# A change to a kernel

A Trainium2 kernel in raw Bass. Each change is traced through the code before it is run; then its result is given, and at the end why.

## The inputs

From the reference program:

~~~python
D_MODEL = 1024
BATCH = 1
SEQ = 512
DEPTH = 1
CHUNK = 64
Q_BLOCK = 128
ROPE_THETA = 500000.0
EPS = 1e-6
NEG = -1e30
MLA_HEADS = 8
MLA_Q_LORA = 384
MLA_KV_LORA = 256
MLA_NOPE = 64
MLA_ROPE = 32
MLA_V = 64
DSA_HEADS = 8
DSA_HEAD_DIM = 64
DSA_ROT = DSA_HEAD_DIM // 4
IDX_HEADS = 8
IDX_DIM = 64
IDX_ROT = IDX_DIM // 4
DSA_TOPK_MAX = 256
N_GROUPS = 8
EXPERTS_PER_GROUP = 4
N_EXPERTS = N_GROUPS * EXPERTS_PER_GROUP
EXPERT_FF = 256
TOPK_IN_GROUP = 2
IN_SIZES = (
    MLA_Q_LORA,
    MLA_KV_LORA,
    MLA_ROPE,
    DSA_HEADS * DSA_HEAD_DIM,
    DSA_HEADS * DSA_HEAD_DIM,
    DSA_HEADS * DSA_HEAD_DIM,
    IDX_HEADS * IDX_DIM,
    IDX_DIM,
    IDX_HEADS,
    D_MODEL,
    D_MODEL,
)
IN_WIDTH = sum(IN_SIZES)
N_META = 16
CONV_WIDTH = D_MODEL
CONV_KERNEL = 31
RWKV_HEAD = 64
RWKV_HEADS = D_MODEL // RWKV_HEAD
RWKV_WIDTH = RWKV_HEADS * RWKV_HEAD
DECAY_LORA = 64
ICLR_LORA = 64
GATE_LORA = 160
D_FF = 2816
FFN_KERNEL = 3
ALPHA = (2.0 * DEPTH) ** 0.25
def setup_inputs(seed=0):
    out = dict(first_inputs(seed))
    for name, value in second_inputs(seed + 1).items():
        if name != "x":
            out[name + "_2"] = value
    return out
def setup_inputs(seed=0):
    import zlib
    import numpy as np
    out = dict(_drawn_inputs(seed))
    spreads = {}
    factors = {'mla_q_norm_g': 2.944, 'b_router_group': 2.857, 'b_router_expert': 3.609}
    for name, (base, spread) in spreads.items():
        noise = np.random.default_rng([zlib.crc32(name.encode()), seed]).standard_normal(out[name].shape)
        drawn = base * np.exp(spread * noise) if base else spread * noise
        out[name] = __import__('jax').numpy.asarray(drawn.astype(out[name].dtype))
    for name, factor in factors.items():
        out[name] = (out[name] * factor).astype(out[name].dtype)
    return out
~~~

## The kernel

This version passes the check below. Parts that the changes do not touch are left out, as marked.

~~~python
import itertools
from contextlib import ExitStack
import numpy as np
import concourse.bass as bass
from concourse import mybir
F32 = mybir.dt.float32
F32R = mybir.dt.float32r
ALU = mybir.AluOpType
ACT = mybir.ActivationFunctionType
AX = mybir.AxisListType.X
P = 128
D = 1024
KD = D // P
T1 = 512
META = 16
# ... lines 16 to 27 left out
N_EXP, FF = 32, 256
# ... lines 29 to 31 left out
NF = D_FF // P
# ... lines 33 to 48 left out
PAIRS = N_EXP // 2
SLOTS = P // 2
# ... lines 51 to 57 stand in the diff
    ("ln_in_g", 8), ("ln_in_b", 8), ("b_gate", 16), ("conv_dw", 8 * TAPS), ("conv_dw_b", 8),
    ("conv_ln_g", 8), ("conv_ln_b", 8), ("mu", 27), ("w0", 8), ("a0", 8), ("k_k", 8), ("k_a", 8),
# ... lines 60 to 79 left out
C1, N1 = offsets(CONST1)
# ... lines 81 to 85 left out
def shape_constants():
# ... lines 87 to 98 left out
    def rotation(starts, rot):
        half = rot // 2
# ... lines 101 to 209 left out
def program(nc, x_t, slabs, moe_units, params_d, router_bias, const0, const1, const2, meta_rows, final_row, out):
    top = ExitStack()
    with top:
        count = [0]
        first_sems = []
        def sem(name, first=None):
            count[0] += 1
            if first is None:
                return top.enter_context(nc.semaphore(name))
            first_sems.append(nc.alloc_semaphore(name=name))
            return first_sems[-1]
        def sbt(ctx, name, shape, dt=F32):
            return ctx.enter_context(nc.sbuf_tensor(name, shape, dt))
# ... lines 223 to 241 left out
        def k0(name, n=P, at=0):
            return c0[:, C0[name] + at:C0[name] + at + n]
# ... lines 244 to 254 left out
        def load_slabs(sp, name=None):
# ... lines 256 to 335 left out
        class Operand:
# ... lines 337 to 346 left out
            def act(self, act, first=0, end=None):
                for k in range(first, end or self.kt):
# ... lines 349 to 351 left out
                    scaling, func, gain, bias = self.finish
# ... lines 353 to 457 left out
        def normalize(tag, src, dst, kt, t, mean, gain, bias=None, eps=EPS_RMS, func=None, sent=None, left=None, enter=None, split=None):
            centre = bias is not None
            summed, centred, squared, sq_used, rooted, scaled = norm_sems
            b_ = {id(s): norm_base[i] for i, s in enumerate(norm_sems)}
# ... lines 462 to 464 left out
            with ExitStack() as ctx:
                sq = [sbt(ctx, f"{tag}_sq{i}", [P, t]) for i in range(4)]
                std = sbt(ctx, tag + "_std", [P, t])
                rstd = left or sbt(ctx, tag + "_rstd", [P, t])
                with block() as b:
# ... lines 470 to 495 left out
                    def _(act):
# ... lines 497 to 511 left out
                        nc.scalar.activation(fold(std[:, :], t), A(1, t), ACT.Sqrt,
                                             bias=k0("eps", 1, eps)).then_inc(rooted, 1)
# ... lines 514 to 542 left out
                    if sent:
                        @b.sync
                        def _(sp):
                            done, stored, to = sent
                            for k in range(kt):
                                sp.wait_ge(done, k + 1)
                                sp.dma_start(to[:, k, :], dst(k)).then_inc(stored, 16)
# ... lines 550 to 554 left out
        class RunningNorm:
# ... lines 556 to 588 left out
            def pe_end(self, pe):
# ... lines 590 to 596 left out
                self.pe_total(1, self.sq[3], False).then_inc(running["totalled"], 1)
# ... lines 598 to 601 left out
            def dve_tile(self, dve, i, evicted):
                tt, stt = nc.vector.tensor_tensor, nc.vector.scalar_tensor_tensor
                x, t, S, Q, sq = self.x, self.t, self.S, self.Q, self.sq
# ... lines 605 to 625 left out
                if i == 4:
                    add(4)
                    self.wait(dve, "squared", 2)
                    tt(Q, sq[0], sq[1], ALU.add).then_inc(running["q_used"], 2)
                for k in {4: (2, 3), 5: (4,), 6: (5, 6)}.get(i, ()):
# ... lines 631 to 637 left out
                    tt(Q, Q, sq[k % 4], ALU.add).then_inc(running["q_used"], 1)
# ... lines 639 to 667 left out
            def act_tile(self, act, i):
                for k in range(4) if i == 3 else range(i, i + 1) if i > 3 else ():
# ... lines 670 to 672 left out
                    nc.scalar.activation(self.sq[k % 4], self.x(k), ACT.Square).then_inc(running["squared"], 1)
            def act_end(self, act):
                W, n = self.W, self.n
                self.wait(act, "var_made", 1)
                nc.scalar.activation(self.small[3][0:W, 0:n], self.small[2][0:W, 0:n], ACT.Sqrt,
                                     bias=k0("eps", 1, self.eps)[0:W, :]).then_inc(running["rooted"], 1)
        loaded, h_turned = sem("inputs_loaded"), sem("h_turned")
        gain_in = sem("ent_gain_in")
        v_back = [sem("v_back_first"), sem("v_back_rest")]
        def first_block(first, xt, meta_t):
            with ExitStack() as c1x:
                c1_at = -(-nc.sbuf_base // 32) * 32
                c1 = sbt(c1x, "c1", [P, N1])
                def k1(name, n=P, at=0):
# ... lines 687 to 690 left out
                def load(sp):
                    sp.dma_start(c0[:, :], const0).then_inc(c0_here, 16)
                    for k in range(KD):
                        sp.dma_start(xt[:, k, :], x_t[:, k, :]).then_inc(x_here[k], 16)
                    sp.dma_start(par[:, :], params_d).then_inc(loaded, 16)
                    load_slabs(sp)
                    sp.dma_start(c1[:, :], const1).then_inc(c1_here, 16)
                    sp.wait_ge(loaded, 16)
                def arrived(eng, k):
                    if k == 0:
# ... lines 701 to 706 stand in the diff
                    in_w = Weights(in_ctx, "in", side="right")
# ... lines 708 to 720 stand in the diff
            first_slabs = w.ahead("conv_in")
            came = [sem(f"ent_rows_in{t}") for t in range(4)]
# ... lines 723 to 726 left out
            with ExitStack() as ex, block() as b:
                rows = lambda n: nc.alloc_sbuf_tensor_at(n, [P, D], F32, offset=at + 4 * D * next(place))
# ... lines 729 to 731 left out
                total, minus, sq, var, ease, root = (sbt(ex, "ent_" + n, [P, 4]) for n in ("total", "minus", "sq", "var", "ease", "root"))
                dummy = sbt(ex, "ent_dummy", [P, 1])
                EPS_OF_LN, EPS_OF_RMS = 1e-5, 1e-6
                one = lambda y, t: y[:, t:t + 1]
                @b.sync
                def _(sp):
# ... lines 738 to 743 stand in the diff
                    sp.wait_ge(const2_in, 16)
                @b.gpsimd
# ... lines 746 to 748 left out
                def _(pe):
                    for t in range(4):
                        pe.wait_ge(normed, t + 1)
                        for k in range(KD):
                            mm = nc.tensor.transpose(bank(k)[:, t * P:(t + 1) * P], y[t][:, k * P:(k + 1) * P], k0("ident"))
# ... lines 754 to 756 left out
                def _(act):
# ... lines 758 to 761 left out
                    def rooted_variance(t):
                        act.wait_ge(eased, t + 1)
                        act.wait_ge(centred, t + 1)
                        nc.scalar.activation(one(root, t), one(var, t), ACT.Sqrt, scale=1.0 / D, bias=one(ease, t)).then_inc(rooted, 1)
# ... lines 766 to 768 left out
                    for t in range(4):
# ... lines 770 to 772 left out
                        nc.scalar.activation(spare[0][:, :], x[t][:, :], ACT.Square, accum_out=one(sq, t)).then_inc(squared, 1)
# ... lines 774 to 781 left out
                def _(dve):
                    v = nc.vector
                    L = lambda ins: link("dve", dve, ins)
                    def scaled(t):
                        if t == 0:
                            dve.wait_ge(gain_in, 16)
# ... lines 788 to 792 left out
                        v.tensor_scalar(one(minus, t), one(total, t), -1.0 / D, None, ALU.mult).then_inc(gained, 1)
                    def easing(t):
                        dve.wait_ge(squared, t + 1)
                        v.tensor_scalar(one(ease, t), one(sq, t), EPS_OF_LN / D, EPS_OF_LN * EPS_OF_RMS, ALU.mult, ALU.add).then_inc(eased, 1)
# ... lines 797 to 806 left out
                    for t in range(4):
                        scaled(t)
                        easing(t)
                        if t:
# ... lines 811 to 822 stand in the diff
            cc_at = here()
            cc = sbt(att, "cc", [P, 5, T1])
            kr = sbt(att, "kr", [P, T1])
            sel = [None] + [sbt(att, f"sel{i}", [P, (i + 1) * P]) for i in range(1, 4)]
            ga = h
            def rotated(dve, swapped, sined, cosed, roped, i, x, kind, prod):
# ... lines 829 to 831 left out
                nc.vector.tensor_tensor(prod[i % 2][0:rows, :], prod[i % 2][0:rows, :],
                                        k1("sin96" if kind else "sin64", T1)[0:rows, :], ALU.mult).then_inc(sined, 1)
                nc.vector.tensor_tensor(x, x, k1("cos96" if kind else "cos64", T1)[0:rows, :], ALU.mult).then_inc(cosed, 1)
# ... lines 835 to 842 left out
            with ExitStack() as px:
# ... lines 844 to 853 left out
                with block() as b:
                    sq = lambda i: gb[:, i % 4, :]
# ... lines 856 to 858 left out
                    def _(pe):
                        def late(i):
                            if i == 0:
                                pe.wait_ge(c1_here, 16)
                            if i < FIRST_ROPE:
                                pe.wait_ge(c_sq, i + 1)
                                n, mat, k, kt = (2, "mean384", i, 3) if i < 3 else (3, "mean256", i - 3, 2)
                                nc.tensor.matmul(acc[n][:, 1, :], k1(mat), sq(i), start=(k == 0), stop=(k == kt - 1)).then_inc(c_summed, 1)
# ... lines 867 to 897 left out
                    def _(act):
                        w.begin(act, ["c_q"], hx)
                        def root(j, n):
                            act.wait_ge(c_summed, n)
                            nc.scalar.activation(std(j), acc[2 + j][:, 1, :], ACT.Sqrt, bias=k0("eps", 1, EPS_RMS)).then_inc(c_root, 1)
                        def take(i):
# ... lines 904 to 907 left out
                            if i < FIRST_ROPE:
# ... lines 909 to 911 left out
                                nc.scalar.activation(sq(i), dests[i], ACT.Square).then_inc(c_sq, 1)
# ... lines 913 to 925 left out
                    def _(dve):
                        hx.dve(dve)
                        dve.wait_ge(c1_here, 16)
                        for i in range(NT - FIRST_ROPE):
                            dve.wait_ge(tile_out, FIRST_ROPE + i + 1)
                            rotated(dve, swapped, sined, cosed, roped, i, dests[FIRST_ROPE + i], FIRST_ROPE + i == KR, prod)
                            if i == 5:
# ... lines 933 to 936 left out
                                for k in range(5):
                                    gain = pcol("mla_q_norm_g", k) if k < 3 else pcol("mla_kv_norm_g", k - 3)
# ... lines 939 to 1064 left out
            w = Weights(mix, "wo", 2, side="right")
# ... lines 1066 to 1071 left out
            oy_ready, oy_out, y_sum = sem("oy_ready", True), sem("oy_out", True), sem("y_sum", True)
            xo_ready, xo_out = sem("xo_ready", True), sem("xo_out", True)
# ... lines 1074 to 1083 stand in the diff
                    def tally(k):
                        o = PCOL["router"] + 40 * k
# ... lines 1086 to 1088 left out
                        nc.tensor.matmul(acc[1][64:128, 1, :], k0("mean1024", 64), sq[k % 4][:, :], start=(k == 0),
# ... lines 1090 to 1106 left out
                def _(act):
# ... lines 1108 to 1122 left out
                    nc.scalar.activation(mstat[:, 3:4], mstat[:, 2:3], ACT.Sqrt, scale=1.0 / D,
                                         bias=k0("eps", 1, EPS_LN)[0:META, :]).then_inc(m_rooted, 1)
                    def take(i):
                        act.wait_ge(xo_out, i + 1)
                        nc.scalar.activation(h[:, i, :], xt[:, i, :], ACT.Copy, scale=pcol("norm_ffn_g", i)).then_inc(gained, 1)
                        if i >= 4:
                            act.wait_ge(tallied, i - 3)
                        nc.scalar.activation(sq[i % 4][:, :], xt[:, i, :], ACT.Square).then_inc(squared, 1)
                    tile_loop(act, w, [("w_out", KD, 8)], take)
                @b.vector
                def _(dve):
# ... lines 1134 to 1138 left out
                    nc.vector.tensor_scalar(mstat[:, 1:2], mstat[:, 0:1], -1.0 / D, None, ALU.mult).then_inc(m_centred, 1)
# ... lines 1140 to 1172 left out
                    w.all_pool(pool, ["w_o_a", "w_o_b", "w_out"])
                @b.sync
# ... lines 1175 to 1180 stand in the diff
            pairs = [(kind, qt, i) for kind in kinds for qt in range(4) for i in range(HEADS // 2)]
            NP = len(pairs)
            two = range(2)
            with ExitStack() as ax, block() as b:
# ... lines 1185 to 1192 left out
                to = lambda p, half: half[:, pairs[p][2], pairs[p][1] * P:(pairs[p][1] + 1) * P]
# ... lines 1194 to 1232 left out
                def _(dve):
# ... lines 1234 to 1246 left out
                    def low(p):
                        o = pairs[p][0][4]
                        dve.wait_ge(o_hi, p + 1)
                        nc.vector.tensor_tensor(to(p, o.lo), obank(p), to(p, o.hi).bitcast(F32), ALU.subtract).then_inc(o_lo, 1)
# ... lines 1251 to 1261 left out
                def _(act):
# ... lines 1263 to 1273 left out
                    def high(p):
                        act.wait_ge(o_ready, p + 1)
                        nc.scalar.activation(to(p, pairs[p][0][4].hi), obank(p), ACT.Copy).then_inc(o_hi, 1)
# ... lines 1277 to 1291 left out
        def route(xt, x1, h, k1, h_tok, comb, rank, passes, first_units, make_onehot, list_slots, indices, fetch):
# ... lines 1293 to 1295 left out
            x_turned, x_parted = sem("rt_x_turned", True), sem("rt_x_parted", True)
            with ExitStack() as rx, block() as b:
                rb = sbt(rx, "rt_bias", [P, 40])
                lg = sbt(rx, "rt_lg", [P, 4, 40])
                df, e1 = sbt(rx, "rt_df", [P, 4, 8]), sbt(rx, "rt_e1", [P, 4, 8])
                g8, hot = sbt(rx, "rt_g8", [P, 4, 8]), sbt(rx, "rt_hot8", [P, 4, 8])
                t32, a32, b32 = (sbt(rx, f"rt_{n}32", [P, 4, 32]) for n in "tab")
                small = sbt(rx, "rt_small", [P, 10, 4])
                cnt, limits = sbt(rx, "rt_cnt", [P, 2]), sbt(rx, "rt_limits", [P, 2, 7])
# ... lines 1305 to 1310 stand in the diff
                by_token = acc[2][:, 1, 0:384].rearrange("p (t n) -> p t n", t=4)
                def bc(i, n):
                    return small[:, i, :].unsqueeze(2).to_broadcast([P, 4, n])
# ... lines 1314 to 1324 stand in the diff
                    nc.gpsimd.memset(lgt[:, :], 0.0).then_inc(cleared, 1)
                    nc.gpsimd.memset(chosen[:, 4, :], 0.0).then_inc(cleared, 1)
# ... lines 1327 to 1332 left out
                def _(pe):
                    pe.wait_ge(lgt_made, 2)
                    for tok in range(4):
                        mm = nc.tensor.transpose(by_token[:, tok, :], lgt[:, tok * P:(tok + 1) * P], k0("ident")[0:96, 0:96])
                    mm.then_inc(lg_turned, 1)
                    for i in range(8):
                        if i >= 4:
                            pe.wait_ge(parted, i - 3)
                        tok, half = i // 2, i % 2
# ... lines 1342 to 1345 left out
                    def x_rows(i):
# ... lines 1347 to 1350 left out
                        tok, half = i // 2, i % 2
# ... lines 1352 to 1354 left out
                        mm.then_inc(x_turned, 1)
# ... lines 1356 to 1359 left out
                    nc.tensor.matmul(places[:, 0:5 * N_EXP], k1("before"), chosen[:, :, :].rearrange("p t n -> p (t n)"), start=True, stop=False)
                    for t in range(4):
                        mm = nc.tensor.matmul(places[:, N_EXP * (t + 1):5 * N_EXP].rearrange("p (a n) -> p a n", a=4 - t), k1("ones"),
                                              chosen[:, t, :].unsqueeze(1).to_broadcast([P, 4 - t, N_EXP]), start=False, stop=(t == 3))
# ... lines 1364 to 1371 stand in the diff
                    L = lambda ins: link("dve", dve, ins)
                    dve.wait_ge(cleared, 1)
# ... lines 1374 to 1420 left out
                    L(v.tensor_tensor(comb[:, :, :, 0:2], of_pair(a32), of_pair(b32), ALU.add))
                    dve.wait_ge(ranked, 1)
                    L(v.scalar_tensor_tensor(out=rank[:, :, :], in0=acc[3][:, 1, 0:4 * N_EXP].rearrange("p (t n) -> p t n", t=4),
                                             scalar=AWAY, in1=chosen[:, 0:4, :], op0=ALU.add, op1=ALU.mult))
# ... lines 1425 to 1431 stand in the diff
                    indices(dve, 0, 0, first=True)
                    make_onehot(dve, 0, 2)
                    indices(dve, 0, 1, first=True)
                @b.scalar
                def _(act):
                    act.wait_ge(cleared, 1)
                    nc.scalar.activation(lgt[0:40, :], acc[0][0:40, 1, :], ACT.Copy).then_inc(lgt_made, 1)
                    nc.scalar.activation(dummy[:, 0:1], k0("eps", 1, EPS_RMS), ACT.Sqrt)
                    act.wait_ge(lg_turned, 1)
                    nc.scalar.activation(rstd[:, :], by_token[:, :, 64], ACT.Sqrt, bias=k0("eps", 1, EPS_RMS)).then_inc(rooted, 1)
# ... lines 1442 to 1447 left out
                    def x_rows(i):
                        act.wait_ge(x_turned, i + 1)
                        nc.scalar.activation(x1[:, i // 2, i % 2 * 512:i % 2 * 512 + 512], acc[i % 4][:, 0, :], ACT.Copy).then_inc(x_parted, 1)
                    act.wait_ge(shifted, 1)
                    nc.scalar.activation(e1[:, :, :], df[:, :, :], ACT.Exp).then_inc(exped, 1)
                    act.wait_ge(paired, 1)
# ... lines 1454 to 1466 stand in the diff
            whole = lambda i: h[:, 2 * i:2 * i + 2, :].rearrange("p a t -> p (a t)")
            rows, xts = [whole(0), whole(1)], [whole(2), whole(3)]
            number = {key: u for u, key in enumerate(MOE_UNITS)}
            LOADS = 16 * MOE_N // MOE_RING
            USED = MOE_N // 2
            used = [sem("moe_first_used", True), sem("moe_second_used", True)]
            onehot, listed, index_made, taken = sem("onehot_made", True), sem("slots_listed", True), sem("index_made", True), sem("list_taken", True)
            unused_found, x_turned = sem("unused_found", True), sem("rows_turned", True)
# ... lines 1475 to 1477 left out
            silued, hid_made, hid_turned, hidt_made = sem("silued", True), sem("hid_made", True), sem("hid_turned", True), sem("hidt_made", True)
            put_back, y_free, stepped, moved_on = sem("rows_back", True), sem("y_free", True), sem("pool_stepped", True), sem("moved_on", True)
            bank = lambda i: acc[i // 2][:, i % 2, :]
            GU, Y, XT, HT = (0, 1), (2, 3), (4, 5), 6
            the_list = bank(7)[:, 256:261]
            SIDE = (slice(0, SLOTS), slice(SLOTS, P))
            by_row = lambda ap: bass.IndirectOffsetOnAxis(ap=ap[:, 0:1], axis=0)
# ... lines 1485 to 1504 stand in the diff
                v = nc.vector
                dve.wait_ge(listed, at + n + 1)
                v.tensor_scalar(unused[:, :], the_list[:, 4:5], 0.0, k1("unused", 1), ALU.is_equal, ALU.mult).then_inc(unused_found, 1)
                if first:
                    ins = v.tensor_scalar(index[n % 2][:, :], the_list[:, 4:5], -1.0, 0.0, ALU.add, ALU.max)
                dve.wait_ge(unused_found, at + n + 1)
                if not first:
                    ins = v.scalar_tensor_tensor(out=index[n % 2][:, :], in0=the_list[:, 4:5], scalar=-1.0, in1=unused[:, :],
# ... lines 1513 to 1519 left out
            def fetch(pool, at, n, first=False):
                pool.wait_ge(index_made, at + n + 1)
                if n >= 2:
                    pool.wait_ge(x_turned, at * 2 + 2 * n - 2)
# ... lines 1524 to 1529 left out
            with ExitStack() as tx:
                route(xt, x1, h, k1, sbt(tx, "h_tok", [P, 4, D]), comb, rank, passes, first_units,
                      make_onehot, list_slots, indices, fetch)
# ... lines 1533 to 1539 stand in the diff
                        body(ps * PAIRS)
                def consumed(eng, at, key):
                    for side in range(2):
                        u = number[key + (side,)]
# ... lines 1544 to 1550 stand in the diff
                        for j in range(MOE_RING):
                            sp.wait_ge(used[j % 2], turn * (MOE_RING // 2) + j // 2 + 1)
                            sp.dma_start(ringm[j][:, :], moe_units[bass.ds(chunk * MOE_RING + j, 1)]
                                         .rearrange("a p n -> (a p) n")).then_inc(unit_here[j], 16)
                @b.tensor
                def _(pe):
                    mmul = nc.tensor.matmul
                    def turn_rows(at, n):
                        pe.wait_ge(fetched[n % 2], at * 8 + 16 * (n // 2) + 16)
                        for k in range(KD):
                            mm = nc.tensor.transpose(bank(XT[k // 4])[:, k % 4 * P:k % 4 * P + P], rows[n % 2][:, k * P:(k + 1) * P],
                                                     k0("ident"))
                            if k % 4 == 3:
                                mm.then_inc(x_turned, 1)
                    def body(at):
                        def unit(key):
                            u = number[key]
                            pe.wait_ge(unit_here[u % MOE_RING], at * (LOADS // PAIRS) + 16 * (u // MOE_RING + 1))
                            return ringm[u % MOE_RING], used[u % 2]
                        def gate_up(n):
                            for made in xt_half:
                                pe.wait_ge(made, at + n + 1)
                            if n >= 2:
                                pe.wait_ge(hid_made, at + n - 1)
                            for i in range(2):
                                pair = [unit((n, "gate_up", i, side)) for side in range(2)]
                                for q in range(4):
                                    k = 4 * i + q
                                    for side, (w, done) in enumerate(pair):
                                        mm = mmul(bank(GU[n % 2])[SIDE[side], :], xts[n % 2][:, k * P + SLOTS * side:k * P + SLOTS * side + SLOTS],
                                                  w[:, q * 512:q * 512 + 512], start=(k == 0), stop=(k == KD - 1))
                                        if q == 3:
                                            mm.then_inc(done, 1)
# ... lines 1584 to 1590 stand in the diff
                            if n:
                                for out_ in y_half:
                                    pe.wait_ge(out_, at + n)
                            pair = [unit((n, "down", 0, side)) for side in range(2)]
# ... lines 1595 to 1601 stand in the diff
                        gate_up(0)
                        list_slots(pe, at, 2)
                        turn_rows(at, 1)
                        for n in range(PAIRS):
                            if n + 1 < PAIRS:
                                gate_up(n + 1)
                            turn_hidden(n)
                            if n + 3 < PAIRS + 2:
                                list_slots(pe, at, n + 3)
# ... lines 1611 to 1613 left out
                        for out_ in y_half:
                            pe.wait_ge(out_, at + PAIRS)
# ... lines 1616 to 1618 left out
                def _(act):
                    cp_ = lambda d, s_: nc.scalar.activation(d, s_, ACT.Copy)
                    nc.scalar.activation(idle[:, :], k0("eps", 1, 3), ACT.Silu)
                    def slots(at, n):
                        act.wait_ge(x_turned, at * 2 + 2 * n + 1)
                        cp_(xts[n % 2][:, 0:512], bank(XT[0])).then_inc(xt_half[0], 1)
# ... lines 1625 to 1633 stand in the diff
                                act.wait_ge(y_free, at + n)
                            cp_(ys[:, 0:512], bank(Y[0])).then_inc(y_half[0], 1)
                        silu(0)
                        slots(at, 1)
                        for n in range(PAIRS):
                            if n + 1 < PAIRS:
                                silu(n + 1)
                            if n + 2 < PAIRS + 1:
                                slots(at, n + 2)
                            rows_out(n)
                        act.wait_ge(y_free, at + PAIRS)
# ... lines 1645 to 1647 left out
                def _(dve):
                    v = nc.vector
                    def slots(at, n):
                        dve.wait_ge(x_turned, at * 2 + 2 * n + 2)
                        v.tensor_copy(xts[n % 2][:, 512:1024], bank(XT[1])).then_inc(xt_half[1], 1)
                    def body(at):
# ... lines 1654 to 1666 stand in the diff
                                dve.wait_ge(y_free, at + n)
                            v.tensor_copy(ys[:, 512:1024], bank(Y[1])).then_inc(y_half[1], 1)
                        def next_ranks():
                            dve.wait_ge(onehot, at + PAIRS)
                            v.tensor_scalar(rank[:, :, :], rank[:, :, :], -float(SLOTS), None, ALU.add).then_inc(moved_on, PAIRS)
                            dve.wait_ge(moved_on, at + PAIRS)
# ... lines 1673 to 1689 left out
                        dve.wait_ge(y_free, at + PAIRS)
# ... lines 1691 to 1693 left out
                def _(pool):
                    def body(at):
# ... lines 1696 to 1709 left out
                        pool.wait_ge(fetched[1], at * 8 + 8 * PAIRS + 16)
# ... lines 1711 to 1717 left out
        def mixers(rx, pool_of_h, h, k2, wa, enter):
            xg = sbt(rx, "xg", [P, 2, T2])
            kk_r, r = pool_of_h[:, :, :, :].rearrange("p s k t -> p s (k t)"), pool_of_h[:, 1, :, :]
            here = lambda: -(-nc.sbuf_base // 32) * 32
# ... lines 1722 to 1747 left out
        def convolution_and_keys(cx, w, cp, cv, cv_at, v_at, a_at, wa, xg, h, r, k, v, a, wc, k2, last_y):
# ... lines 1749 to 1769 left out
            ksq_made, ksq_used, rooted, bounded, inverted, owned = (sem("kk_" + n) for n in ("sq", "summed", "root", "bounded", "inverted", "owned"))
# ... lines 1771 to 1781 left out
            with ExitStack() as nx, block() as b:
# ... lines 1783 to 1796 left out
                ksq, sq = lambda i: kk[:, i, :], lambda q: kk[:, q % 4, :]
# ... lines 1798 to 1805 left out
                def _(pe):
# ... lines 1807 to 1814 left out
                    def behind_gate(i):
                        if i == GATE:
                            pe.wait_ge(conv_done, 8)
                            pe.wait_ge(s_made, 1)
                            over(LN, k0("mean1024"), total).then_inc(summed, 1)
# ... lines 1820 to 1822 left out
                        elif i == GATE + 3:
                            pe.wait_ge(centred, 8)
                            pe.wait_ge(q_made, 1)
                            over(LN, k0("mean1024"), total_sq).then_inc(sq_summed, 1)
# ... lines 1827 to 1850 left out
                def _(act):
# ... lines 1852 to 1876 left out
                    def squares(first, end):
                        for q in range(first, end):
# ... lines 1879 to 1882 left out
                            nc.scalar.activation(sq(q), cv[:, q, :], ACT.Square).then_inc(squared, 1)
# ... lines 1884 to 1955 left out
                def _(dve):
# ... lines 1957 to 1988 left out
                    def mix(i):
# ... lines 1990 to 2091 left out
                    nc.gpsimd.tensor_copy(own[:, :, :], k0("ident")[0:16, 0:16].unsqueeze(2).to_broadcast([16, 16, 64])).then_inc(owned, 1)
# ... lines 2093 to 2130 left out
        def recurrence(r, k, v, kk, a, o, wc, k2, kk_r, last_y):
# ... lines 2132 to 2235 left out
            with ExitStack() as nx, block() as b:
                unit = lambda name: [sbt(nx, f"{name}{u}", [P, 8, CH]) for u in two]
                both = lambda name: sbt(nx, name, [P, 16, CH])
                of = lambda x, u: x[:, 8 * u:8 * u + 8, :]
# ... lines 2240 to 2251 left out
                S = [sbt(nx, f"S{i}", [P, 8, 64]) for i in range(3)]
# ... lines 2253 to 2270 left out
                def _(pe):
                    mmul = nc.tensor.matmul
# ... lines 2273 to 2297 left out
                    def level_x(ti, u, l):
# ... lines 2299 to 2306 left out
                        for q, c, c0_, cn in items(ti):
                            here, there = part(c, cn), part(1 - c, cn)
# ... lines 2309 to 2396 left out
                                mm = nc.tensor.transpose(rows, x, k0("ident"))
# ... lines 2398 to 2503 left out
                def rows_of(eng_copy, ti, w, g, from_bank):
# ... lines 2505 to 2508 left out
                    for c, (c0_, cn) in enumerate(tiles[ti][2]):
                        rows = part(c, cn)
                        if w == TM_V:
                            to = uv[c]
                        elif w == TM_K:
                            to = ak(ti, c)
                        elif c == 0:
                            to = ak(ti, 1)
                        elif stays(ti + 1):
                            to = ak(ti + 1, 0)
# ... lines 2519 to 2583 left out
                def _(dve):
# ... lines 2585 to 2600 left out
                    half, joined = some.rearrange("p (i j) -> p i j", j=8), flat(prods).rearrange("p (i j k) -> p i j k", i=8, j=8)
# ... lines 2602 to 2780 left out
        def group_norm_and_gate(xt, r, k, v, o, xg, k2, h, w):
# ... lines 2782 to 2785 left out
            with ExitStack() as nx, block() as b:
                sq = [xt[:, 2 * i:2 * i + 2, :].rearrange("p a t -> p (a t)")[:, 0:T3] for i in range(4)]
# ... lines 2788 to 2878 left out
                    nc.gpsimd.tensor_copy(own[:, :, :], k0("ident")[0:16, 0:16].unsqueeze(2).to_broadcast([16, 16, 64])).then_inc(owned, 1)
# ... lines 2880 to 2972 left out
        def ffn(h, free_at, spare_at, ln1, w, w_at):
            up_ready, up_read, tapped, silued, hid_made = (sem("ff_" + n) for n in ("up_ready", "up_read", "tapped", "silued", "hid"))
            dn_ready, dn_out, stored = sem("ff_dn_ready"), sem("ff_dn_out"), sem("out_stored")
            with ExitStack() as fx:
# ... lines 2977 to 2979 left out
                hid = sbt(fx, "ff_hid", [P, NF, T3])
                ht = lambda q: h[:, q, O3:]
                wd = Weights(fx, "fd", 2, free_at)
                EARLY = 8
                spare = [free_at + 2 * 4096 + 4 * T1 * i for i in range(4)] + spare_at + [
                    low_at + 4 * T1 * i for i in range((w_at - low_at) // (4 * T1))]
                early = [(f"fd_x{n}{f}", f + (n == "lo") * EARLY) for n in ("hi", "lo") for f in range(EARLY)]
                early = [nc.alloc_sbuf_tensor_at(name, [P, T1], F32R, offset=spare[i]) if i < len(spare) else sbt(fx, name, [P, T1], F32R)
# ... lines 2988 to 2990 left out
                with ExitStack() as ux, block() as b:
# ... lines 2992 to 3016 left out
                    def _(act):
                        hx.act(act)
                        act.wait_ge(padded, 4)
                        def silu(f):
# ... lines 3021 to 3119 left out
        with ExitStack() as second:
            with ExitStack() as first:
                meta_t = first.enter_context(nc.sbuf_tensor("meta_t", [P, KD, META], F32, side="right"))
                xt = first.enter_context(nc.sbuf_tensor("xt", [P, KD, T1], F32, side="right"))
                x1, gain = first_block(first, xt, meta_t)
# ... lines 3125 to 3148 left out
~~~

## The check

Each version is built for the chip and then run in the instruction-level simulator with its race detector on. The run must end, and the outputs must be finite and agree with the reference within bounds. A version can fail by a data race, a semaphore race, a deadlock, NaN or inf, wrong values, a read of memory that it has not written, or a refusal by the build. The simulator fills memory that was never written with NaN and refuses most reads of bytes that still belong to an earlier tile.

## Change 1, to the kernel above

~~~diff
--- before.py
+++ after.py
@@ -51,7 +51,8 @@
 MOE_STEPS = [("gate_up", 0)] + [step for n in range(PAIRS) for step in (("gate_up", n + 1), ("down", n)) if step[1] < PAIRS]
 MOE_UNITS = [(n, kind, i, side) for kind, n in MOE_STEPS for i in range(2 if kind == "gate_up" else 1) for side in range(2)]
 MOE_N = len(MOE_UNITS)
-MOE_RING = 12
+MOE_RING = 16
+MOE_EARLY, MOE_HIGH = 3, 12
 UNIT = 2 * D
 PARAM_COLS = [
     ("norm_mix_g", 8), ("mla_q_norm_g", 3), ("mla_kv_norm_g", 2), ("norm_ffn_g", 8), ("final_norm_g", 8),
@@ -701,6 +702,7 @@
                         eng.wait_ge(c0_here, 16)
                     eng.wait_ge(x_here[k], 16)
                 c1_here = sem("c1_here", True)
+                unit_here, earliest = [sem(f"moe_in{j}", True) for j in range(MOE_RING)], []
                 with ExitStack() as mix:
                     mix_rstd = sbt(mix, "mix_rstd", [P, T1])
                     in_ctx = ExitStack()
@@ -708,13 +710,12 @@
                     normalize("mix", lambda k: xt[:, k, :], lambda k: h[:, k, :], KD, T1, k0("mean1024"),
                               None, left=mix_rstd, enter=(load, arrived), split=(in_w, "c_q"))
                     with ExitStack() as att:
-                        attention_part(att, mix, xt, h, k1, mix_rstd, meta_t, c1_here, in_ctx, in_w, c1_at + 4 * C1["cos64"])
+                        attention_part(att, mix, xt, h, k1, mix_rstd, meta_t, c1_here, in_ctx, in_w, c1_at + 4 * C1["cos64"],
+                                       unit_here, earliest)
                 x1 = first.enter_context(nc.sbuf_tensor("x1_tok", [P, 4, D], F32, side="right"))
                 gain = xt[:, 0:2, :].rearrange("p a t -> p (a t)")
-                def for_seam(sp):
-                    sp.dma_start(gain, final_row.to_broadcast([P, D])).then_inc(gain_in, 16)
                 with ExitStack() as mx:
-                    experts(mx, xt, x1, h, k1, for_seam)
+                    experts(mx, xt, x1, h, k1, unit_here, earliest)
             return x1, gain
         def enter_second(x1, gain, meta_t, h, c2, turned, w, at):
             const2_in = sem("const2_in")
@@ -738,6 +739,8 @@
                     for t in range(4):
                         sp.dma_start(x[t][:, :], moe_d[t * P:(t + 1) * P, :]).then_inc(came[t], 16)
                         sp.dma_start(y[t][:, :], moe_d[T1 + t * P:T1 + (t + 1) * P, :]).then_inc(came[t], 16)
+                        if t == 0:
+                            sp.dma_start(gain, final_row.to_broadcast([P, D])).then_inc(gain_in, 16)
                     sp.dma_start(c2[:, :], const2).then_inc(const2_in, 16)
                     for t in range(4):
                         sp.wait_ge(came[t], 32)
@@ -811,12 +814,13 @@
                             inverted(t - 1)
                     dve.wait_ge(normed, 3)
                     inverted(3)
-        def attention_part(att, mix, xt, h, k1, mix_rstd, meta_t, c1_here, in_ctx, w, tables_at):
+        def attention_part(att, mix, xt, h, k1, mix_rstd, meta_t, c1_here, in_ctx, w, tables_at, unit_here, earliest):
             here = lambda: -(-nc.sbuf_base // 32) * 32
             qk_at = here()
             qb, kb = sbt(att, "qb", [P, 4, T1]), sbt(att, "kb", [P, 4, T1])
             qi_at = here()
             qi, ki = sbt(att, "qi", [P, 4, T1]), sbt(att, "ki", [P, T1])
+            vb_at = here()
             vb = sbt(att, "vb", [P, 4, 512])
             wi = sbt(att, "wi", [P, 4, HEADS])
             gb = sbt(att, "gb", [P, KD, T1])
@@ -1074,10 +1078,13 @@
             gained, squared, tallied = sem("xo_gained", True), sem("xo_squared", True), sem("xo_tallied", True)
             with ExitStack() as px, block() as b:
                 yx = Operand(px, "yo", KD, T1, hi=nc.alloc_sbuf_tensor_at("yo_xhi", [P, KD, T1], F32R, offset=qk_at))
-                sq = [sbt(px, f"xo_sq{i}", [P, T1]) for i in range(4)]
+                sq = [nc.alloc_sbuf_tensor_at(f"xo_sq{i}", [P, T1], F32, offset=vb_at + 4 * T1 * i) for i in range(4)]
                 mrow, mspare, mstat = (sbt(px, "xo_meta_" + n, [META, c]) for n, c in (("rows", D), ("squares", D), ("stats", 4)))
                 m_in, m_centred, m_squared, m_rooted, m_normed, m_turned, m_scaled = (sem("meta_" + n, True) for n in (
                     "in", "centred", "squared", "rooted", "normed", "turned", "scaled"))
+                earliest.extend(nc.alloc_sbuf_tensor_at(f"moe_ring{u}", [P, UNIT], F32, offset=nc.sbuf_top - 4 * UNIT * (u + 1))
+                                for u in range(MOE_EARLY))
+                assert nc.sbuf_base <= nc.sbuf_top - 4 * UNIT * MOE_EARLY
                 yx.start(lambda k: h[:, k, :])
                 @b.tensor
                 def _(pe):
@@ -1175,6 +1182,8 @@
                 def _(sp):
                     sp.dma_start(mrow[:, :], meta_rows).then_inc(m_in, 16)
                     load_slabs(sp, "w_out")
+                    for u, early in enumerate(earliest):
+                        sp.dma_start(early[:, :], moe_units[u]).then_inc(unit_here[u], 16)
         attend_sems = [sem("att_" + n, True) for n in ("s_ready", "s_out", "probs", "scaled", "pt_ready", "pt_out", "o_ready", "o_hi", "o_lo")]
         def attend(kinds, w):
             s_ready, s_out, probs, scaled, pt_ready, pt_out, o_ready, o_hi, o_lo = attend_sems
@@ -1305,6 +1314,7 @@
                 chosen = sbt(rx, "rt_chosen", [P, 5, N_EXP])
                 c32 = sbt(rx, "rt_c32", [P, 4, N_EXP])
                 lgt = sbt(rx, "rt_lgt", [96, T1])
+                second_onehot = sbt(rx, "rt_onehot", [P, 4, 2, SLOTS])
                 rstd, dummy = sbt(rx, "rt_rstd", [P, 4]), sbt(rx, "rt_dummy", [P, 2])
                 cleared, lgt_made, lg_turned = sem("rt_cleared", True), sem("rt_lgt_made", True), sem("rt_lg_turned", True)
                 rooted, inverted = sem("rt_rooted", True), sem("rt_inverted", True)
@@ -1314,11 +1324,13 @@
                 @b.sync
                 def _(sp):
                     sp.dma_start(rb[:, :], router_bias.to_broadcast([P, 40])).then_inc(biased, 16)
-                    first_units(sp, 0, 4)
+                    first_units(sp, MOE_EARLY, 6)
                     for t in range(4):
                         sp.wait_ge(parted, 2 * t + 2)
                         sp.dma_start(tok_d[t * P:(t + 1) * P, :], h_tok[:, t, :]).then_inc(kept, 16)
-                    first_units(sp, 4, MOE_RING)
+                    first_units(sp, 6, MOE_HIGH)
+                    sp.wait_ge(x_turned, 8)
+                    first_units(sp, MOE_HIGH, MOE_HIGH + 2)
                     sp.wait_ge(kept, 64)
                 @b.gpsimd
                 def _(pool):
@@ -1364,8 +1376,8 @@
                     mm.then_inc(ranked, 1)
                     for i in range(4, 8):
                         x_rows(i)
-                    for n in range(2):
-                        list_slots(pe, 0, n)
+                    list_slots(pe, 0, 0)
+                    list_slots(pe, 0, 1, second_onehot)
                 @b.vector
                 def _(dve):
                     v = nc.vector
@@ -1425,7 +1437,7 @@
                     L(v.tensor_scalar(rank[:, :, :], rank[:, :, :], -AWAY, None, ALU.add))
                     L(v.tensor_reduce(cnt[:, 0:1], acc[3][:, 1, 4 * N_EXP:5 * N_EXP], AX, ALU.max))
                     make_onehot(dve, 0, 0)
-                    make_onehot(dve, 0, 1)
+                    make_onehot(dve, 0, 1, second_onehot)
                     L(v.tensor_tensor(limits[:, 1, :], cnt[:, 0:1].to_broadcast([P, 7]), limits[:, 0, :], ALU.is_gt))
                     L(v.tensor_reduce(cnt[:, 1:2], limits[:, 1, :], AX, ALU.add))
                     L(v.tensor_scalar(passes[:, :], cnt[:, 1:2], 1.0, None, ALU.add))
@@ -1454,13 +1466,15 @@
                     nc.scalar.activation(small[:, 5, :], small[:, 3, :], ACT.Exp).then_inc(exped2, 1)
                     for i in range(8):
                         x_rows(i)
-        def experts(mx, xt, x1, h, k1, for_seam):
+        def experts(mx, xt, x1, h, k1, unit_here, earliest):
             comb, rank = sbt(mx, "comb", [P, 4, PAIRS, 5]), sbt(mx, "rank", [P, 4, N_EXP])
             I32 = mybir.dt.int32
             passes = mx.enter_context(nc.sbuf_tensor("passes", [P, 1], I32))
-            ringm = [mx.enter_context(nc.sbuf_tensor(f"moe_ring{j}", [P, UNIT], F32, side="right")) for j in range(MOE_RING)]
-            unit_here = [sem(f"moe_in{j}", True) for j in range(MOE_RING)]
-            gm = [sbt(mx, f"onehot{i}", [P, 4, 2, SLOTS]) for i in range(2)]
+            mx.enter_context(nc.sbuf_tensor("moe_earliest", [P, MOE_EARLY, UNIT], F32, side="right"))
+            ringm = earliest + [mx.enter_context(nc.sbuf_tensor(f"moe_ring{j}", [P, UNIT], F32, side="right"))
+                                for j in range(MOE_EARLY, MOE_HIGH)]
+            ringm += [xt[:, i:i + 4, :].rearrange("p a t -> p (a t)") for i in (0, 4)]
+            gm = sbt(mx, "onehot", [P, 4, 2, SLOTS])
             index = [mx.enter_context(nc.sbuf_tensor(f"index{i}", [P, 1], I32)) for i in range(2)]
             index_y = [mx.enter_context(nc.sbuf_tensor(f"index_y{i}", [P, 1], I32)) for i in range(8)]
             unused, cs = sbt(mx, "unused_slot", [P, 1]), sbt(mx, "comb_slots", [P, 4])
@@ -1485,20 +1499,20 @@
             def first_units(sp, lo, hi):
                 for u in range(lo, hi):
                     sp.dma_start(ringm[u][:, :], moe_units[u]).then_inc(unit_here[u], 16)
-            def make_onehot(dve, at, n):
+            def make_onehot(dve, at, n, to=gm):
                 if n >= 2:
-                    dve.wait_ge(listed, at + n - 1)
+                    dve.wait_ge(listed, at + (n if n >= 3 else 1))
                 pair = 2 * (n % PAIRS)
-                nc.vector.tensor_tensor(gm[n % 2][:, :, :, :],
+                nc.vector.tensor_tensor(to[:, :, :, :],
                                         k1("iota", SLOTS).unsqueeze(1).unsqueeze(1).to_broadcast([P, 4, 2, SLOTS]),
                                         rank[:, :, pair:pair + 2].unsqueeze(3).to_broadcast([P, 4, 2, SLOTS]),
                                         ALU.is_equal).then_inc(onehot, 1)
-            def list_slots(pe, at, n):
+            def list_slots(pe, at, n, of=gm):
                 pe.wait_ge(onehot, at + n + 1)
                 if n:
                     pe.wait_ge(taken, at + n)
                 for t in range(4):
-                    mm = nc.tensor.matmul(the_list, gm[n % 2][:, t, :, :].rearrange("p s n -> p (s n)"), comb[:, t, n % PAIRS, :],
+                    mm = nc.tensor.matmul(the_list, of[:, t, :, :].rearrange("p s n -> p (s n)"), comb[:, t, n % PAIRS, :],
                                           start=(t == 0), stop=(t == 3))
                 mm.then_inc(listed, 1)
             def indices(dve, at, n, first=False):
@@ -1533,7 +1547,8 @@
             with ExitStack() as ex, block() as b:
                 ys = sbt(ex, "y_rows", [P, D])
                 idle = sbt(ex, "silu_idle", [P, 1])
-                sl, hid, hidt = [[sbt(ex, f"{n}{i}", [P, FF]) for i in range(2)] for n in ("silu", "hid", "hid_t")]
+                sl, hid, hidt = (sbt(ex, n, [P, FF]) for n in ("silu", "hid", "hid_t"))
+                ringm.extend(sbt(ex, f"moe_ring{j}", [P, UNIT]) for j in range(MOE_HIGH + 2, MOE_RING))
                 def each_pass(eng, body):
                     count = eng.value_load(passes[0:1, 0:1], min_val=1, max_val=T1 // SLOTS)
                     with eng.Fori(0, count) as ps:
@@ -1544,7 +1559,7 @@
                         eng.wait_ge(used[u % 2], at * (USED // PAIRS) + u // 2 + 1)
                 @b.sync
                 def _(sp):
-                    for_seam(sp)
+                    first_units(sp, MOE_HIGH + 2, MOE_RING)
                     count = sp.value_load(passes[0:1, 0:1], min_val=1, max_val=T1 // SLOTS)
                     with sp.Fori(0, count * (MOE_N // MOE_RING) - 1) as turn:
                         chunk = (turn + 1) % (MOE_N // MOE_RING)
@@ -1584,7 +1599,7 @@
                         def turn_hidden(n):
                             pe.wait_ge(hid_made, at + n + 1)
                             for f in range(2):
-                                mm = nc.tensor.transpose(bank(HT)[:, f * P:(f + 1) * P], hid[n % 2][:, f * P:(f + 1) * P], k0("ident"))
+                                mm = nc.tensor.transpose(bank(HT)[:, f * P:(f + 1) * P], hid[:, f * P:(f + 1) * P], k0("ident"))
                             mm.then_inc(hid_turned, 1)
                         def down(n):
                             pe.wait_ge(hidt_made, at + n + 1)
@@ -1595,7 +1610,7 @@
                             for f in range(2):
                                 for half in range(2):
                                     for side, (w, done) in enumerate(pair):
-                                        mm = mmul(bank(Y[half])[SIDE[side], :], hidt[n % 2][:, f * P + SLOTS * side:f * P + SLOTS * side + SLOTS],
+                                        mm = mmul(bank(Y[half])[SIDE[side], :], hidt[:, f * P + SLOTS * side:f * P + SLOTS * side + SLOTS],
                                                   w[:, f * D + half * 512:f * D + half * 512 + 512], start=(f == 0), stop=(f == 1))
                                         if f == 1 and half == 1:
                                             mm.then_inc(done, 1)
@@ -1625,9 +1640,9 @@
                     def body(at):
                         def silu(n):
                             consumed(act, at, (n, "gate_up", 1))
-                            if n >= 2:
-                                act.wait_ge(hid_made, at + n - 1)
-                            nc.scalar.activation(sl[n % 2][:, :], bank(GU[n % 2])[:, 0:FF], ACT.Silu).then_inc(silued, 1)
+                            if n:
+                                act.wait_ge(hid_made, at + n)
+                            nc.scalar.activation(sl[:, :], bank(GU[n % 2])[:, 0:FF], ACT.Silu).then_inc(silued, 1)
                         def rows_out(n):
                             consumed(act, at, (n, "down", 0))
                             if n:
@@ -1654,13 +1669,13 @@
                         def hidden(n):
                             dve.wait_ge(silued, at + n + 1)
                             dve.wait_ge(taken, at + n + 1)
-                            if n >= 2:
-                                dve.wait_ge(hid_turned, at + n - 1)
-                            v.scalar_tensor_tensor(out=hid[n % 2][:, :], in0=sl[n % 2][:, :], scalar=cs[:, n % 4:n % 4 + 1],
+                            if n:
+                                dve.wait_ge(hid_turned, at + n)
+                            v.scalar_tensor_tensor(out=hid[:, :], in0=sl[:, :], scalar=cs[:, n % 4:n % 4 + 1],
                                                    in1=bank(GU[n % 2])[:, FF:2 * FF], op0=ALU.mult, op1=ALU.mult).then_inc(hid_made, 1)
                         def turned(n):
                             dve.wait_ge(hid_turned, at + n + 1)
-                            v.tensor_copy(hidt[n % 2][:, :], bank(HT)[:, 0:FF]).then_inc(hidt_made, 1)
+                            v.tensor_copy(hidt[:, :], bank(HT)[:, 0:FF]).then_inc(hidt_made, 1)
                         def rows_out(n):
                             consumed(dve, at, (n, "down", 0))
                             if n:
~~~

### Trace

1. The hunks in order.
- Constants: `MOE_RING` goes from 12 to 16, with new `MOE_EARLY, MOE_HIGH = 3, 12`.
- `first_block`: `unit_here` (16 semaphores) and the list `earliest` are made before attention; `for_seam` is removed.
- `enter_second`: the `gain` load moves here.
- Attention: `vb_at` is recorded and `xo_sq0..3` move onto `vb`. Three ring buffers go below `nc.sbuf_top`, and SP loads units 0 to 2 into them.
- Route: adds `rt_onehot`, splits the unit loads into 3–5, 6–11 and 12–13, and adds a wait on `x_turned`.
- Experts: ring slots 12 and 13 lie in `xt`, 14 and 15 in `ex`. `gm`, `sl`, `hid` and `hidt` become single buffers, the first three with changed waits.

2. Ring arithmetic. `PAIRS` is 16, so there are 64 gate_up units and 32 down units: `MOE_N` = 96. 96/16 = 6 turns per pass and `LOADS` = 96. The PE wait is `at * 6 + 16 * (u // 16 + 1)`. For u=0 this is 16, for u=47 it is 48, for u=95 it is 96, and for u=0 of pass 1 (at=16) it is 112. Each slot gets 6 loads of 16 per pass, so the counts agree. SP refills slot j on turn t after `used[j % 2]` reaches `8t + j//2 + 1`. Unit 16 replaces unit 0 after the first even use. `count * 6 - 1` turns plus the first fill gives every load. The counting closes.

3. List order in `ringm`: three `earliest`, slots 3 to 11 (nine), two `xt` views, then two in `ex`: 3+9+2+2 = 16. `xt[:, i:i + 4, :]` holds 4*512 = 2048 = `UNIT` elements. The calls cover 0–2, 3–5, 6–11, 12–13 and 14–15, each once. The names `moe_ring0..11`, `14` and `15` do not collide.

4. Does the load into `xt` beat a reader? SP waits `x_turned` at 8, and `mm.then_inc(x_turned, 1)` sits at the end of each of the eight `x_rows`. The Trainium skill says matmuls complete in program order, so 8 means every transpose of `xt` is over. The `wait_ge(parted, ...)` chain before it does not depend on these loads, so no cycle appears.

5. `gain` is `xt[:, 0:2, :]`, now also part of slot 12. Its load moved past the expert block, and `dve.wait_ge(gain_in, 16)` still precedes the use. The last use of slot 12 is before that block ends. Closed.

6. One-hot buffers. In route, n=0 writes `gm`, n=1 writes `second_onehot`, and n=2 writes `gm` after `listed >= 1`, which is list 0, the only reader of `gm` so far. For n=3 the wait is `listed >= at+3`, so list 2 is finished. Could a later pass use n=2 with the weak wait `at + 1`? PE lists 2 to 17 per pass, and the call with n=2 is printed in route only; the calls in DVE's body are left out. If the body runs on to n=18, the wait is `at+18`, which covers list 17. Nothing printed breaks it.

7. Does the tighter wait make a cycle? Making n+3 needs list n+2, which PE runs right after `turn_hidden(n-1)` and needs `taken` n+2, from `indices` n+1. `indices(n+2)` already waits for that same list. For n=0, list 2 follows `gate_up(0)` and needs `taken` 2, from route's `indices` 1. No cycle shows.

8. Single `sl`: `silu(n)` waits `hid_made >= at+n`, so `hidden(n-1)` has read it. Trips: silu(1) waits 1, silu(8) waits 8, silu(15) waits 15. At the next pass, silu(0) follows `act.wait_ge(y_free, at + PAIRS)`, behind row output 15 and therefore hidden 15.
Single `hid`: `hidden(n)` waits `hid_turned >= at+n`, so the transposes of n-1 are over. At the pass boundary DVE itself waited for `at+16` in `turned(15)`.

9. Single `hidt`: `turned(n)` has no wait on `down(n-1)`. Is the reader over? On PE, `turn_hidden(n)` follows `down(n-1)`, and `turned(n)` waits `hid_turned >= at+n+1`. In-order completion of matmuls makes that increment imply the end of `down(n-1)`.
Possible cycle: hidden(n+1) needs turn_hidden(n), which needs gate_up(n+1) and down(n-1). The latter needs row output n-2, an iteration earlier. No loop.

10. `ex` space: 4096 for `ys`, 3072 for the three small buffers and 16384 for two units, 23552 in all plus padding. The route region was `h_tok` 16384 plus about 8 KiB. The right side keeps 12 units, and `gm` gives up 2048. No excess shows. The bytes of slots 14 and 15 overlap `h_tok`, but its stores finished at `sp.wait_ge(kept, 64)`.

11. `xo_sq` on `vb`: 4*2048 = 8192 = `vb` exactly. The last reads of `vb` should be in `attend`, an earlier block. Whether a hidden operand placed at `qi_at` reaches into `vb` is in the left-out lines.

12. Early buffers. During `xo` they start at `nc.sbuf_top - 8192 * (u + 1)`, with `w` ("wo", 2 buffers, right side) above them. The assert covers the left side's growth. After `mix` closes, `x1_tok` takes 4*1024*4 = 16384 bytes on the right, then `moe_earliest` reserves 24576 below it. The addresses match only if "wo" occupies 16384 bytes on the right.
If it takes two 4096-byte buffers in all, slot 0 would lie inside `x1_tok`, which ACT writes in route. In `ffn`, `free_at + 2 * 4096` is where the spare space starts after `Weights(fx, "fd", 2, free_at)`. That either means 8192 in total, or high parts at `free_at` with low parts elsewhere. The body of `Weights` is left out. Two high and two low buffers give 4*4096 = 16384, the exact size of `x1_tok`. This stays open.

13. Units 0 to 2 are written in `xo` with `unit_here[u]` +16, and `gate_up(0)` waits 16 on each. The semaphores exist before either use. The total count rises by 4; the total cannot be formed.

14. Weighing. The printed handshakes all close. The riskiest new access is the DMA into `earliest`, whose bytes must survive until `moe_earliest` covers them. `unit_here` orders write and read, and the hidden width of "wo" decides the place. A mismatch would show as a conflict between `x1_tok` and slot 0. With the printed lines consistent, a pass is the likelier forecast.

Verdict before the run: it passes the check (chance of passing: 66 in 100).

### Result

The version passed the check. It also gave the right result on a Trainium2 chip.

## Why change 1 passed

A near version read memory that it had not written, or went out of bounds:

~~~text
RuntimeError: Attempt to read data for sbuf tensor moe_ring0 (id: 87) accessed memory that's potentially conflicting with
  - moe_early0_3991 (line 1085, 
~~~

From that version to this one (the hunks that bear on the fault; 3 others are left out):

~~~diff
--- before.py
+++ after.py
@@ -1083,6 +1083,6 @@
                 m_in, m_centred, m_squared, m_rooted, m_normed, m_turned, m_scaled = (sem("meta_" + n, True) for n in (
                     "in", "centred", "squared", "rooted", "normed", "turned", "scaled"))
-                earliest = [nc.alloc_sbuf_tensor_at(f"moe_early{u}", [P, UNIT], F32, offset=nc.sbuf_top - 4 * UNIT * (u + 1))
-                            for u in range(MOE_EARLY)]
+                earliest.extend(nc.alloc_sbuf_tensor_at(f"moe_ring{u}", [P, UNIT], F32, offset=nc.sbuf_top - 4 * UNIT * (u + 1))
+                                for u in range(MOE_EARLY))
                 assert nc.sbuf_base <= nc.sbuf_top - 4 * UNIT * MOE_EARLY
                 yx.start(lambda k: h[:, k, :])
@@ -1467,9 +1467,11 @@
                     for i in range(8):
                         x_rows(i)
-        def experts(mx, xt, x1, h, k1, unit_here):
+        def experts(mx, xt, x1, h, k1, unit_here, earliest):
             comb, rank = sbt(mx, "comb", [P, 4, PAIRS, 5]), sbt(mx, "rank", [P, 4, N_EXP])
             I32 = mybir.dt.int32
             passes = mx.enter_context(nc.sbuf_tensor("passes", [P, 1], I32))
-            ringm = [mx.enter_context(nc.sbuf_tensor(f"moe_ring{j}", [P, UNIT], F32, side="right")) for j in range(MOE_HIGH)]
+            mx.enter_context(nc.sbuf_tensor("moe_earliest", [P, MOE_EARLY, UNIT], F32, side="right"))
+            ringm = earliest + [mx.enter_context(nc.sbuf_tensor(f"moe_ring{j}", [P, UNIT], F32, side="right"))
+                                for j in range(MOE_EARLY, MOE_HIGH)]
             ringm += [xt[:, i:i + 4, :].rearrange("p a t -> p (a t)") for i in (0, 4)]
             gm = sbt(mx, "onehot", [P, 4, 2, SLOTS])
~~~

The easiest place to break was the handover of ring slots 0 to 2 from the output-projection block to the expert block. SP fills them early: `sp.dma_start(early[:, :], moe_units[u]).then_inc(unit_here[u], 16)`. PE reads them much later through `ringm[u % MOE_RING]`, after waiting on `unit_here`.

What keeps this right is `ringm = earliest + [...]`. The tensors that the DMAs wrote are the same tensors that the matmuls read, so the written bytes are known under the name that is read. `moe_earliest` only reserves space over them on the right side and is never accessed.

The near version wrote through `moe_early{u}` and read through separately allocated `moe_ring0` to `moe_ring2` at the bytes meant to be the same. Its message names exactly that: a read of `moe_ring0` met bytes "potentially conflicting with" `moe_early0_3991`. The simulator refuses most reads of bytes that still belong to another tensor. That rule comes from the stated check and the message, not from a skill page.

The message also shows that slot 0 and the early buffer overlapped in memory. That the reservation covers the early buffers exactly is likely, since the passing run met no conflict with `x1_tok`; the body of `Weights` is left out.

The trace in hindsight. The forecast was right. Step 12 picked the right place and step 14 ranked it first, but neither looked beyond the addresses and the order that `unit_here` gives. The deciding fact, that writer and reader share one tensor through `ringm = earliest + [...]`, appears in step 3 only as list order and names that "do not collide"; nobody asked under which name the bytes were written.

Step 13's "The total count rises by 4" stands: `sem("moe_in…", True)` already existed for 12 slots and now exists for 16.

The pass settles the doubt of step 12 for the simulated run. Steps 6, 7, 11, 12 and 13 rested partly on left-out lines.

To carry over. When a buffer is filled early at a fixed address and read after a later allocation covers it, check that the read goes through the same tensor that the load wrote, besides checking that the addresses agree.
